# A change to a kernel

A Trainium2 kernel in raw Bass. Each change is traced through the code before it is run; then its result is given, and at the end why.

## The inputs

From the reference program:

~~~python
D_MODEL = 1024
BATCH = 1
SEQ = 256
DEPTH = 2
DEC_BATCH = 8
DEC_SEQ = 4
PAST_LEN = 1024
PAGE_SIZE = 128
HEAD_DIM = 64
ROT_DIM = HEAD_DIM // 4
ROPE_THETA = 500000.0
EPS = 1e-6
BLK = 128
NEG = -1e30
H_A = 8
Q_LORA = 384
KV_LORA = 256
NOPE_A = 64
ROPE_A = 32
V_A = 64
MLA_SCALE = (NOPE_A + ROPE_A) ** -0.5
H_B = 8
DIL_PATTERNS = ((128, 1), (512, 4), (2048, 16))
B_WINDOW = 2048
H_C = 16
KV_C = 4
C_WINDOW = 128
F_DENSE = 2816
N_EXPERTS = 8
TOP_K = 2
F_EXPERT = 3584
N_AB = (DEPTH + 1) // 2
N_C = DEPTH // 2
OFF_KV = Q_LORA
OFF_KR = Q_LORA + KV_LORA
OFF_B = Q_LORA + KV_LORA + ROPE_A
D_IN_AB = OFF_B + 3 * H_B * HEAD_DIM
D_CAT_AB = H_A * V_A + H_B * HEAD_DIM
D_QKV_C = (H_C + 2 * KV_C) * HEAD_DIM
kernel_name = 'hybrid_mla_dilated_swa_sink_moe_step'
F32 = jnp.float32
~~~

The reference program's inputs, by name, type and shape:

~~~text
x_prompt: float32 [1, 256, 1024]
x_sample: float32 [8, 4, 1024]
c_prompt: float32 [1, 1024]
c_sample: float32 [8, 1024]
cache_mla_ckv: float32 [1, 80, 128, 256]
cache_mla_krope: float32 [1, 80, 128, 32]
cache_b_k: float32 [1, 8, 1024, 8, 64]
cache_b_v: float32 [1, 8, 1024, 8, 64]
cache_c_k: float32 [1, 8, 128, 4, 64]
cache_c_v: float32 [1, 8, 128, 4, 64]
page_table: int32 [8, 8]
w_ada: float32 [2, 1024, 6144]
b_ada: float32 [2, 6144]
g_pre_mix: float32 [2, 1024]
g_post_mix: float32 [2, 1024]
g_pre_ffn: float32 [2, 1024]
g_post_ffn: float32 [2, 1024]
w_in_ab: float32 [1, 1024, 2208]
g_q_a: float32 [1, 384]
w_q_b: float32 [1, 384, 768]
g_kv_a: float32 [1, 256]
w_kv_b: float32 [1, 256, 8, 128]
w_out_ab: float32 [1, 1024, 1024]
w_ffd_in: float32 [1, 1024, 5632]
w_ffd_out: float32 [1, 2816, 1024]
w_qkv_c: float32 [1, 1024, 1536]
sinks_c: float32 [1, 16]
w_out_c: float32 [1, 1024, 1024]
w_router: float32 [1, 1024, 8]
b_router: float32 [1, 8]
w_moe_in: float32 [1, 8, 1024, 7168]
w_moe_out: float32 [1, 8, 3584, 1024]
~~~

## The kernel

This version passes the check below. Parts that the changes do not touch are left out, as marked.

~~~python
from contextlib import ExitStack
import numpy as np
import concourse.bass as bass
from concourse import mybir
F32 = mybir.dt.float32
I32 = mybir.dt.int32
U32 = mybir.dt.uint32
ALU = mybir.AluOpType
ACT = mybir.ActivationFunctionType
AX_X = mybir.AxisListType.X
D, P, KD = 1024, 128, 8
NTP, NB, TS = 256, 8, 4
NS = NB * TS
NT = NTP + NS
# ... lines 15 to 17 left out
QL, KV, NOPE, RA, HA, HD = 384, 256, 64, 32, 8, 64
HC, GC = 16, 4
FD, NE, FE = 2816, 8, 3584
NFD, NFE = FD // P, FE // P
CB = 32
NT_ADA = 2
WA = 512 // NT_ADA
NA1 = 12
# ... lines 26 to 48 left out
def shape_constants():
# ... lines 50 to 53 left out
    c[:, C_UP:C_UP + 128] = np.triu(np.ones((P, P)), 1)
# ... lines 55 to 58 left out
    for half, at in ((RA // 2, C_RA), (HD // 8, C_RB)):
# ... lines 60 to 95 left out
def ring_plan():
    plan = [("ada0", j, 1) for j in range(12)]
    plan += [("in_ab", j, 1) for j in range(5)]
    plan += [("q_b", 0, 1)]
# ... lines 100 to 120 stand in the diff
        i = n if n < NSLOT else min(range(NSLOT), key=lambda i: done[holds[i]])
        before[n] = None if n < NSLOT else at[holds[i]]
        holds[i] = (kind, j)
        total[i] += 16 * dmas
        at[(kind, j)], slot[(kind, j)], arrived[n] = n, i, total[i]
    return plan, at, slot, before, arrived
# ... lines 127 to 136 left out
def build(nc, t_in, t_out):
    plan, at, slot, before, arrived = ring_plan()
# ... lines 139 to 146 left out
    with ctx:
        def sb(name, shape, dt=F32):
            return ctx.enter_context(nc.sbuf_tensor(name, shape, dt))
        def sem(name):
            return ctx.enter_context(nc.semaphore(name))
# ... lines 152 to 158 left out
        rinv_rstd = sb("rinv_rstd", [P, 2 * NT])
        rinv, rstd = rinv_rstd[:, 0:NT], rinv_rstd[:, NT:2 * NT]
        mod = sb("mod", [P, 2, 48, 9])
        coef = sb("coef", [P, 4, KD, 9])
        cst = sb("cst", [P, NCST])
        gqkv = sb("gqkv", [P, QL + KV])
        vecT = sb("vecT", [P, 160])
        csT = sb("csT", [P, KD, CB])
# ... lines 167 to 179 left out
        sq = work[:, 4608:6912].rearrange("p (k n) -> p k n", k=KD)
# ... lines 181 to 215 left out
        kpad = qkT[:, 2880:3904].rearrange("p (g n) -> p g n", g=GC)
        wukT = mixview(2048).rearrange("p (h c) -> p h c", h=HA)
        kcT_c = wukT.rearrange("p h c -> p (h c)").rearrange("p (b j n) -> p b j n", b=NB, j=2)
        kvb = mixview(2048).rearrange("p (c n) -> p c n", c=2)
# ... lines 220 to 225 stand in the diff
        probsT = mixview(768).rearrange("p (b n) -> p b n", b=2)
        qbd = mixview(1024)
        qbd0 = qbd.rearrange("p (j b n) -> p j b n", b=NB, j=4)
        qbd1 = qbd.rearrange("p (b j n) -> p b j n", b=NB, j=2)
# ... lines 230 to 242 left out
        sil = [gqkv[:, 0:256], gqkv[:, 256:512]]
# ... lines 244 to 265 left out
        ps = ctx.enter_context(nc.psum_tensor("ps", [P, 8 * 512], F32))
        def bank(i, n=512, at_=0, rows=P):
            return ps[0:rows, 512 * i + at_:512 * i + at_ + n]
        ident = cst[:, C_ID:C_ID + 128]
        ones = cst[:, C_ONE:C_ONE + 128]
# ... lines 271 to 277 left out
        sq_done, sq_added, stat_done, std_done = sem("squares_done"), sem("squares_added"), sem("sums_done"), sem("std_done")
        h_part, h_done, x_upd = sem("h_before_shift"), sem("h_done"), sem("x_updated")
        ada_done, ada_row, ada_tp, ada_add = sem("ada_done"), sem("ada_rows_copied"), sem("ada_transposed"), sem("ada_added")
# ... lines 281 to 347 left out
        def t_copies(engine, copy, act, t0, t1):
            for t in range(t0, t1):
                if by_act(t) == act:
                    dst, r0, r1, n = t_dst[t]
                    engine.wait_ge(t_done, t + 1)
                    copy(dst, ps[r0:r1, 512 * (4 + t % 4):512 * (4 + t % 4) + n]).then_inc(t_cpA if act else t_cpV, 1)
# ... lines 354 to 382 left out
        def chunk(kind, j, off, n):
            return ring[:, slot_of(kind, j), off:off + n]
        @block.sync
        def _(sp):
# ... lines 387 to 397 left out
            def ada0():
# ... lines 399 to 402 left out
                with sp.Fori(1, 3) as i:
                    for q in range(4):
                        sp.wait_ge(ada_done, 4 * i + (q - 3))
# ... lines 406 to 413 left out
            def put(kind, j):
# ... lines 415 to 419 left out
                if kind == "in_ab":
                    c0, w = ((0, 384), (384, 288), (672, 512), (1184, 512), (1696, 512))[j]
                    sp.dma_start(chunk(kind, j, 0, 8 * w).rearrange("p (k m) -> p k m", k=KD),
                                 t_in["w_in_ab"][0].rearrange("(k p) m -> p k m", p=P)[:, :, c0:c0 + w]).then_inc(s, 16)
# ... lines 424 to 429 left out
                elif kind in ("bk", "bv"):
                    src = t_in["cache_b_k" if kind == "bk" else "cache_b_v"][0, 4 * (j // 3):4 * (j // 3) + 4].rearrange("b s h d -> b s (h d)")
                    c = j % 3
                    if c < 2:
                        sp.dma_start(chunk(kind, j, 0, 4096).rearrange("p (b n) -> p b n", b=4),
                                     src[:, 512:1024, :].rearrange("b (p i) n -> p b (i n)", i=4)[:, :, 1024 * c:1024 * c + 1024]).then_inc(s, 16)
                    else:
                        for b in range(4):
                            sp.dma_start(chunk(kind, j, 512 * b, 512),
                                         src[b, 0:512, :].rearrange("(g r) n -> g r n", r=16)[:, 0:4, :]).then_inc(s, 16)
# ... lines 440 to 475 left out
            def expert_loads(it, e):
                def put_in(j, g):
                    src = wi[:, bass.ds(e, 1), :, g * FE + 512 * j:g * FE + 512 * j + 512].rearrange("p a k m -> p (a k) m")
                    c = 2 * j + g
                    sp.dma_start(wslot(c).rearrange("p (k m) -> p k m", k=KD), src).then_inc(e_in[c % NMSLOT], 16)
                def put_out(q):
                    src = wo[:, bass.ds(e, 1), 4 * q:4 * q + 4, :].rearrange("p a f m -> p (a f) m")
                    sp.dma_start(wslot(q).rearrange("p (f m) -> p f m", f=4), src).then_inc(e_in[q], 16)
# ... lines 484 to 512 left out
        def _(gp):
            nc.gpsimd.memset(wukT[64:128, :, :], 0.0).then_inc(w_zero, 1)
            gp.dma_start(ptab[:, :], t_in["page_table"].rearrange("b g -> (b g)").rearrange("(a n) -> a n", a=1)).then_inc(s_pt, 16)
            gp.dma_start(gqkv[:, 0:QL], t_in["g_q_a"].broadcast_to([P, QL])).then_inc(s_ld, 16)
            gp.dma_start(gqkv[:, QL:QL + KV], t_in["g_kv_a"].broadcast_to([P, KV])).then_inc(s_ld, 16)
# ... lines 518 to 524 left out
            def store(dst, src, s):
                gp.dma_start(dst, src).then_inc(s, 16)
# ... lines 527 to 564 left out
        def _(pe):
            mm, tp = nc.tensor.matmul, nc.tensor.transpose
            def landed(kind, j):
                pe.wait_ge(s_in[slot_of(kind, j)], arrived[at[(kind, j)]])
            def sums(n):
                if n % 2 or n == 0:
                    pe.wait_ge(sq_added, (n + 1) // 2 + 1)
                    mm(bank(7, NT), ones, sq[:, 0, :], start=True, stop=True).then_inc(stat_done, 1)
                    return
                for k in range(KD):
                    pe.wait_ge(sq_done, 8 * n + k + 1)
                    last = mm(bank(7, NT), ones, sq[:, k, :], start=(k == 0), stop=(k == KD - 1))
                last.then_inc(stat_done, 1)
            def ada_rows(w, b, before_last=None):
# ... lines 579 to 584 left out
                last.then_inc(ada_done, 1)
            def ada_turn(b, rows):
# ... lines 587 to 589 left out
                last.then_inc(ada_tp, 1)
            def ada0():
                def can_turn(i, q, first):
                    pe.wait_ge(ada_row, 4 * i + (q + 1))
                    if q >= 2 or not first:
                        pe.wait_ge(ada_add, 4 * i + (q - 1))
                def turn(q):
                    ada_turn(6 + q % 2, mrow[0][q % 2])
                def round_(i, first):
                    for q in range(4):
                        pe.wait_ge(s_in[q], 16 * i + 16)
                        if q >= 2 or not first:
                            pe.wait_ge(ada_row, 4 * i + (q - 1))
# ... lines 603 to 627 left out
            for k in range(KD):
                if k >= 2:
                    pe.wait_ge(x_cp, k - 1)
                for t, (t0, n) in enumerate(TILES):
                    last = tp(bank(k % 2, n, t0), xtok[0:n, t, 128 * k:128 * k + 128], ident[0:n, 0:n])
                last.then_inc(x_tp, 1)
            pe.wait_ge(c_silu, 1)
            for k in range(KD):
                last = tp(bank(2, 9, 9 * k), cstok[:, 128 * k:128 * k + 128], ident[0:9, 0:9])
            pe.wait_ge(s_ldm, 5 * 16)
            tp(bank(3, 96), vecA, ident[0:96, 0:96])
            tp(bank(3, 64, 96), vecB, ident[0:64, 0:64]).then_inc(c_tp, 1)
            sums(0)
# ... lines 641 to 648 left out
            pe.wait_ge(ada_add, 12)
            for hp in range(4):
                b = t_bank()
                for q in range(4):
                    h, c = 2 * hp + q // 2, q % 2
                    last = tp(bank(b, 128, 128 * q, 64), kvb[:, c, 128 * h:128 * h + 64], ident)
                last.then_inc(t_done, 1)
                nt += 1
            def sample_rows(b, x, w, width, k, nk):
                for g, c0, c in pieces(width):
                    last = mm(piece(b, g, c), x, w[:, c0:c0 + c], start=(k == 0), stop=(k == nk - 1))
                return last
            nz = 0
            for j, w in enumerate((384, 288, 512, 512, 512)):
                landed("in_ab", j)
                wt = chunk("in_ab", j, 0, 8 * w).rearrange("p (k m) -> p k m", k=KD)
                for t, (t0, n) in enumerate(TILES):
# ... lines 666 to 676 left out
            def tp_tiles(src, m):
                nonlocal nt
                b = t_bank()
                for t, (t0, n) in enumerate(TILES):
                    last = tp(bank(b, n, t0, m), src(t, n), ident[0:n, 0:n])
# ... lines 682 to 690 left out
            landed("q_b", 0)
            copied(pe, T_CKV - 1)
            wt = chunk("q_b", 0, 0, 2304).rearrange("p (k m) -> p k m", k=3)
# ... lines 694 to 724 left out
            def key_turn(s, i):
                g = s // 2
                if GROUPS[s] == "B":
                    landed("bk", 3 * g + i // 2)
                else:
                    landed("mla", 2 * g + i // 4)
# ... lines 731 to 737 stand in the diff
                    if n >= 3:
                        pe.wait_ge(kt_cp[(n - 3) % 2], (n - 3) // 2 + 1)
                    if GROUPS[s] == "B":
                        off = 1024 * f + 512 * (i % 2) if i < 4 else 512 * f
                        for j in range(4):
                            last = tp(bank(bk, 128, 128 * j), chunk("bk", 3 * g + i // 2, off + 128 * j, 128), ident)
                    elif f < 2:
                        for q in range(4):
                            last = tp(bank(bk, 128, 128 * q), chunk("mla", 2 * g + i // 4, 1024 * (i % 4) + 512 * f + 128 * q, 128), ident)
                    else:
                        last = tp(bank(bk, 128), krb[:, 128 * i:128 * i + 128], ident)
                    last.then_inc(kt_tp[n % 2], 1)
            def key_scores(s, i):
# ... lines 751 to 757 left out
                c0 = 128 * i
                steps = 4 if GROUPS[s] == "B" else 3
                for j in range(steps):
                    for b in range(4):
                        if GROUPS[s] == "B":
                            q, k = qbd0[:, j, 4 * g + b, :], kb[:, 512 * b + 128 * j:512 * b + 128 * j + 128]
                        elif j < 2:
# ... lines 765 to 767 left out
                        last = mm(ps[32 * b:32 * b + 32, c0:c0 + 128], q, k, start=(j == 0), stop=(j == steps - 1))
# ... lines 769 to 784 left out
            def group_turn(s):
                pe.wait_ge(s_ex, s + 1)
                for q in range(KT_OF[s]):
                    tp(bank(6 + q // 4, 128, 128 * (q % 4)), s_scores[:, 128 * q:128 * q + 128], ident)
                w = s_width(s)
                tp(bank(1, 128, 0, 32), s_scores[:, w:w + 32], ident).then_inc(s_tp, 1)
            def group_values(s, part):
# ... lines 792 to 795 left out
                for q in range(4 * part, min(4 * part + 4, KT_OF[s])):
                    if GROUPS[s] == "B":
                        landed("bv", 3 * g + q // 2)
                    for b in range(4):
                        if GROUPS[s] == "B":
                            v = chunk("bv", 3 * g + q // 2, 1024 * b + 512 * (q % 2) if q < 4 else 512 * b, 512)
                        else:
                            v = chunk("mla", 2 * g + q // 4, 1024 * (q % 4) + 256 * b, 256)
                        last = mm(ps[32 * b:32 * b + 32, 0:w], pT[:, 128 * q + 32 * b:128 * q + 32 * b + 32], v,
# ... lines 805 to 807 left out
                if part:
                    v = z_v[0:NS, 2, :] if GROUPS[s] == "B" else z_ckv[0:NS, 2, :]
                    k0 = s_width(s)
                    mm(bank(0, w), pT[0:NS, k0:k0 + 128], v, start=False, stop=True, skip_group_check=True).then_inc(s_o, 1)
            def group_rows_turn(s):
                pe.wait_ge(s_oc, s + 1)
                for j in range(out_width(s) // 128):
                    last = tp(bank(1, 128, 128 * j), s_scores[:, 128 * j:128 * j + 128], ident)
                last.then_inc(s_ot, 1)
            def unit_scores(u):
# ... lines 818 to 820 left out
                elif u >= NU0 + 4:
                    pe.wait_ge(sc_cp, u - 3)
                if kind in ("Ap", "Bp", "Cp"):
                    for qt, (c0, nk) in enumerate(((0, 128), (128, 256))):
                        q0 = 128 * qt
                        out = bank(score_bank(u), nk, c0)
# ... lines 827 to 830 left out
                        elif kind == "Bp":
# ... lines 832 to 836 left out
                else:
                    keys = kcT_c[:, i, :, :]
                    for c0, n, kk, k0 in ((0, 128, keys, 0), (128, 32, kT1, NTP)):
                        for j in range(2):
                            last = mm(bank(score_bank(u), n, c0, 64), qbd1[:, i, j, :], kk[:, j, k0:k0 + n], start=(j == 0), stop=(j == 1))
                last.then_inc(sc_done, 1)
            def unit_transposes(u):
# ... lines 844 to 852 left out
                if n == 128:
                    for q in range(3):
                        last = tp(bank(b, 128, 128 * (q if q == 0 else 1 + (q - 1))), sc[:, 128 * q:128 * q + 128], ident)
                else:
                    nk = ktiles_of[kind]
                    for q in range(nk):
                        last = tp(bank(b, n, n * q), sc[0:n, 128 * q:128 * q + 128], ident[0:n, 0:n])
                    last = tp(bank(b, n, n * nk, 32), sc[0:n, 128 * nk:128 * nk + 32], ident[0:n, 0:n])
                last.then_inc(pt_tp, 1)
            def unit_pv(u):
# ... lines 863 to 866 left out
                elif u >= NU0:
# ... lines 868 to 875 left out
                elif kind in ("Bp", "Cp"):
# ... lines 877 to 880 left out
                    out = ps[r:r + m, out_bank(u) * 512:out_bank(u) * 512 + 256]
# ... lines 882 to 884 left out
                else:
                    for j in range(2):
                        mm(bank(out_bank(u), 64, 64 * j), chunk("c_cache", 0, 2048 + 256 * i + 128 * j, 128), pT[:, 0:64], start=True, stop=False)
# ... lines 888 to 890 left out
            def ada1_rows(j):
                landed("ada1", j)
                if j:
                    pe.wait_ge(ada_add, 12 + j)
                ada_rows(chunk("ada1", j, 0, 4096).rearrange("p (k m) -> p k m", k=KD), 5)
# ... lines 896 to 901 stand in the diff
                key_turn(0, 1)
                for s in range(4):
                    for i in range(KT_OF[s]):
                        if 1 <= i < KT_OF[s] - 1:
                            key_turn(s, i + 1)
                        key_scores(s, i)
# ... lines 908 to 920 stand in the diff
                        new_scores(s + 1)
                    unit_transposes(u + 3)
                    group_values(s, 0)
# ... lines 924 to 930 left out
            def attention1():
                kt_n = [NFILL // 2, NFILL // 2]
                landed("c_cache", 0)
                for b in range(NB):
                    par = b % 2
                    pe.wait_ge(kt_cp[par], kt_n[par])
                    for j in range(2):
                        last = tp(bank(7 - par, 128, 128 * j), chunk("c_cache", 0, 256 * b + 128 * j, 128), ident)
# ... lines 939 to 952 left out
            for h in range(HA):
# ... lines 954 to 956 left out
                for c in range(2):
                    last = mm(ps[r:r + 64, 512 * (h % 4):512 * (h % 4) + NT], kvb[:, c, 128 * h + 64:128 * h + 128],
                              qlT[:, c, h, :], start=(c == 0), stop=(c == 1))
                last.then_inc(oa_done, 1)
# ... lines 961 to 968 stand in the diff
                for fb in range(2):
                    f = 2 * j + fb
                    if f >= 2:
                        pe.wait_ge(act_done, f - 1)
                    for g in range(2):
                        for k in range(KD):
                            if f == 0 and g == 0:
                                pe.wait_ge(h_done, 8 + k + 1)
# ... lines 977 to 986 stand in the diff
                for t, (t0, n) in enumerate(TILES):
                    if nz >= 19:
                        pe.wait_ge(z_cp, nz - 3)
                    for k in range(KD):
                        if nz == 15:
                            pe.wait_ge(h_done, 16 + k + 1)
                        if n < P:
                            last = sample_rows(nz % 4, hT[:, k, t0:t0 + n], wt[:, k, :], 512, k, KD)
                        else:
# ... lines 996 to 1001 stand in the diff
                tp_tiles(lambda t, n: z_c[0:n, t, 128 * k:128 * k + 128], 128)
            pe.wait_ge(z_rdy, 11)
            for k in range(2):
# ... lines 1005 to 1009 left out
            mm(bank(3, 4), ident, ones[:, 0:4], start=True, stop=True).then_inc(e_o, 4)
            linear_out(2, "out_c", 4, KD, oT)
            mm(bank(3, 4), ident, ones[:, 0:4], start=True, stop=True).then_inc(e_o, 2)
            sums(5)
            sums(6)
            for t, (t0, n) in enumerate(TILES):
# ... lines 1016 to 1020 left out
            for t, (t0, n) in enumerate(TILES):
                for kk in range(2):
# ... lines 1023 to 1025 left out
                    for k in range(4):
                        last = tp(bank(4 + i % 2, 128, 128 * k, n), hT[:, 4 * kk + k, t0:t0 + n], ident)
                    last.then_inc(htok_tp, 1)
            pe.wait_ge(msk_done, 1)
            for t in range(3):
                for tt in range(t + 1):
                    last = mm(bank(1, 8, 8 * t), cst[:, C_UP:C_UP + 128] if tt == t else ones, mask[:, tt, :],
                              start=(tt == 0), stop=(tt == t))
            for tt in range(3):
                last = mm(bank(1, 8, 24), ones, mask[:, tt, :], start=(tt == 0), stop=(tt == 2))
            last.then_inc(pos_done, 1)
            def gather(idx, tokens_ready=False):
                pe.wait_ge(e_pick, idx)
                for k in range(KD):
                    for t, (t0, n) in enumerate(TILES):
# ... lines 1041 to 1045 left out
            def turn_choice(it, wide):
                pe.wait_ge(e_add, NE * it + 2)
                for b, c0, c in ((5, 0, P), (6, P, EXTRA)) if wide else ((5, CAP, P),):
                    for t, (t0, n) in enumerate(TILES):
                        tp(bank(b, n, t0, c), pick[0:n, t, c0:c0 + c], ident[0:n, 0:n])
                    for t, (t0, n) in enumerate(TILES):
                        last = mm(bank(b, 1, 300, c), pick[:, t, c0:c0 + c], cur[:, 1, t:t + 1], start=(t == 0), stop=(t == 2))
# ... lines 1053 to 1055 left out
            def act_turn(it, j):
# ... lines 1057 to 1059 left out
                for i in range(2):
                    last = tp(bank(4, 128, 128 * i), act_a[:, j, 128 * i:128 * i + 128], ident)
                last.then_inc(e_t, 1)
            def narrow_in(it, j, g, w):
# ... lines 1064 to 1066 left out
                for k in range(KD):
                    for a in range(2):
                        last = mm(ps[64 * a:64 * a + 64, 512 * b + 256 * g:512 * b + 256 * g + 256], hsel[:, k, 0:NARROW],
# ... lines 1070 to 1076 left out
            def wide_in(it, j, i, w):
# ... lines 1078 to 1082 left out
                for g in range(2):
# ... lines 1084 to 1088 left out
                    elif i == 3:
                        last.then_inc(e_g, 1)
                    elif i == 0 and j:
# ... lines 1092 to 1140 left out
            def combine(it, wide):
                pe.wait_ge(e_ocA, it + 1)
                pe.wait_ge(e_ocV, it + 1)
                for i, k in enumerate((0, 4, 1, 5, 2, 6, 3, 7)):
# ... lines 1145 to 1148 left out
                    c0 = 128 * (k % 4)
# ... lines 1150 to 1200 left out
        def _(act):
            def fn(out, in_, f, **kw):
                return nc.scalar.activation(out, in_, f, **kw)
            def fn_copy(out, in_):
                return fn(out, in_, ACT.Copy)
            def std(n):
                act.wait_ge(stat_done, n + 1)
                fn(rstd[:, :], bank(7, NT), ACT.Sqrt, scale=1.0 / D, bias=cst[:, C_EPS:C_EPS + 1]).then_inc(std_done, 1)
            def add_shift(n, l, w):
                for k in range(KD):
                    act.wait_ge(h_part, 9 * n + k + 2)
                    fn(hT[:, k, 0:NTP], hT[:, k, 0:NTP], ACT.Identity, bias=mod[:, l, 24 * w + k, 0:1]).then_inc(h_done, 1)
            def f_out(L, n):
                for k in range(KD):
                    act.wait_ge(f_done, 8 * L + k + 1)
                    fn(sq[:, k, :], bank(4 + k % 2, NT), ACT.Square).then_inc(sq_done, 1)
                    fn(fT[:, k, :], bank(4 + k % 2, NT), ACT.Copy).then_inc(f_cp, 1)
                std(n)
            def x_squares(m):
                for k in range(KD):
                    act.wait_ge(x_upd, 8 * m + k + 1)
                    fn(sq[:, k, :], xT[:, k, :], ACT.Square).then_inc(sq_done, 1)
# ... lines 1223 to 1225 left out
            for k in range(KD):
                act.wait_ge(x_tp, k + 1)
                fn(sq[:, k, :], bank(k % 2, NT), ACT.Square).then_inc(sq_done, 1)
                fn(xT[:, k, :], bank(k % 2, NT), ACT.Copy).then_inc(x_cp, 1)
            std(0)
            for j in range(12):
                act.wait_ge(ada_done, j + 1)
                if j >= 2:
                    act.wait_ge(ada_tp, j - 1)
                fn(mrow[0][j % 2], bank(4 + j % 2, WA, 0, CB * NT_ADA), ACT.Copy).then_inc(ada_row, 1)
# ... lines 1236 to 1238 left out
            for j, w in enumerate((384, 288, 512, 512, 512)):
# ... lines 1240 to 1272 left out
                if j < 2:
                    act.wait_ge(z_cp, nz)
                    for t, (t0, n) in enumerate(TILES):
# ... lines 1276 to 1312 left out
            def group_out(s):
# ... lines 1314 to 1319 left out
                else:
                    for r in range(2):
                        for j in range(4):
                            src = ps[64 * r:64 * r + 64, 512 + 128 * j:640 + 128 * j].rearrange("p (b h t) -> p b h t", b=4, t=TS)
                            last = fn(oT[64 * r:64 * r + 64, 4 + j, tok:tok + 16].rearrange("p (b t) -> p b t", t=TS),
                                      src[:, :, 2 * j + r, :], ACT.Copy)
# ... lines 1326 to 1355 left out
            def unit_out(u):
# ... lines 1357 to 1361 left out
                elif kind == "Bp":
                    r = 64 * (i % 2)
                    last = fn(oT[r:r + 64, 4 + i // 2, 0:256], ps[r:r + 64, 2048:2304], ACT.Copy)
                elif kind == "Cp":
                    g = i // 4
                    r = 64 * (g % 2)
                    last = fn(oT[r:r + 64, 4 * (g // 2) + i % 4, 0:256], ps[r:r + 64, 512 * out_bank(u):512 * out_bank(u) + 256], ACT.Copy)
                else:
                    for r in range(2):
                        for j in range(2):
                            c0 = 512 * out_bank(u) + 64 * j + 16 * (2 * j + r)
                            last = fn(oT[64 * r:64 * r + 64, 4 * j:4 * j + 4, tok:tok + TS],
                                      ps[64 * r:64 * r + 64, c0:c0 + 16].rearrange("p (r t) -> p r t", t=TS), ACT.Copy)
                last.then_inc(pv_cp, 1)
            def ada1_copy(j):
# ... lines 1377 to 1382 stand in the diff
                for s in range(4):
                    for i in range(2, KT_OF[s]):
                        key_copies(s, i)
# ... lines 1386 to 1397 stand in the diff
                    unit_out(u + 3)
                    if s < 3:
                        key_copies(s + 1, 0)
                    group_rows(s)
# ... lines 1402 to 1419 left out
            for h in range(0, HA, 2):
                act.wait_ge(oa_done, h + 1)
                fn(oT[0:64, h // 2, :], ps[0:64, 512 * (h % 4):512 * (h % 4) + NT], ACT.Copy).then_inc(oa_cp[0], 1)
            f_out(0, 1)
            x_squares(0)
            add_shift(1, 0, 1)
            for f in range(NFD):
                act.wait_ge(gu_done, f + 1)
# ... lines 1428 to 1433 stand in the diff
            for j in range(3):
                for t, (t0, n) in enumerate(TILES):
                    act.wait_ge(z_done, nz + 1)
# ... lines 1437 to 1439 left out
                    if n < P:
                        for g, c0, c in pieces(512):
# ... lines 1442 to 1444 left out
                            else:
                                last = fn(out[:, c0:c0 + c], piece(nz % 4, g, c), ACT.Copy)
                        last.then_inc(z_cp, 1)
                    else:
                        src = bank(nz % 4)
                        if j < 2:
# ... lines 1451 to 1456 stand in the diff
            x_squares(2)
            add_shift(3, 1, 1)
            act.wait_ge(s_out1, 4 * 16)
            for t, (t0, n) in enumerate(TILES):
# ... lines 1461 to 1470 left out
            def expert(it, p_):
                for j in range(FCH):
                    if j == 3:
                        act.wait_ge(e_ptp, it + 1)
                        for w, c in enumerate((P, EXTRA)):
# ... lines 1476 to 1478 left out
                    for i, b in enumerate(E_BANK[j % 2]):
# ... lines 1480 to 1506 left out
            for k in range(KD):
                fn(sq[:, k, :], fT[:, k, :], ACT.Square).then_inc(sq_done, 1)
# ... lines 1509 to 1515 left out
        def _(dve):
            V = nc.vector
            nv = [0]
            def link(ins):
                nv[0] += 1
                ins.then_inc(chain_v, 1)
                dve.wait_ge(chain_v, nv[0])
            def sample(t, k0=0, k1=KD):
                return t[:, k0:k1, NTP:NT].rearrange("p k (b t) -> p k b t", t=TS)
            def per_batch(t):
                return t[:, :, 1:9].unsqueeze(3).broadcast_to([P, KD, NB, TS])
            def pre_norm(n, l, w):
                sh = mod[:, l, 24 * w:24 * w + 8, :]
                if n:
                    dve.wait_ge(x_upd, 4 * n)
                else:
                    dve.wait_ge(x_cp, KD)
                link(V.tensor_tensor(sample(hT), sample(xT), per_batch(coef[:, 2 * w, :, :]), ALU.mult))
                dve.wait_ge(std_done, n + 1)
                link(V.reciprocal(rinv[:, :], rstd[:, :]))
                link(V.tensor_tensor(sample(hT), sample(hT), sample_rinv(), ALU.mult))
                V.tensor_tensor(sample(hT), sample(hT), per_batch(sh), ALU.add).then_inc(h_part, 1)
                for k in range(KD):
                    V.scalar_tensor_tensor(out=hT[:, k, 0:NTP], in0=xT[:, k, 0:NTP], scalar=coef[:, 2 * w, k, 0:1],
                                           in1=rinv[:, 0:NTP], op0=ALU.mult, op1=ALU.mult).then_inc(h_part, 1)
            def sample_rinv():
                return rinv[:, NTP:NT].rearrange("p (b t) -> p b t", t=TS).unsqueeze(1).broadcast_to([P, KD, NB, TS])
            def add_square(n, k):
                if k == 0:
                    return
                dve.wait_ge(sq_done, 8 * n + k + 1)
                ins = V.tensor_tensor(sq[:, 0, :], sq[:, 0, :], sq[:, k, :], ALU.add)
                if k < KD - 1:
                    link(ins)
                else:
                    ins.then_inc(sq_added, 1)
            def post_norm(n, m, w):
                g = coef[:, 2 * w + 1, :, :]
                for k in range(KD):
                    if m == 3:
                        dve.wait_ge(sq_done, 8 * n + k + 1)
# ... lines 1557 to 1563 left out
                link(last)
                dve.wait_ge(std_done, n + 1)
                link(V.reciprocal(rinv[:, :], rstd[:, :]))
# ... lines 1567 to 1571 left out
                for k in range(KD):
                    if k + 1 < KD:
                        scaled(k + 1)
                    dve.wait_ge(chain_v, base + k + 1)
# ... lines 1576 to 1583 stand in the diff
                        if name == "pre":
                            V.scalar_tensor_tensor(out=coef[:, 2 * w, :, :], in0=src, scalar=1.0, in1=g, op0=ALU.add, op1=ALU.mult)
                        else:
                            last = V.tensor_tensor(coef[:, 2 * w + 1, :, :], src, g, ALU.mult)
                link(last)
            def rope(x, n, heads, half, tab, ta, tb, done=None, value=0):
# ... lines 1590 to 1594 left out
                link(V.tensor_tensor(tb[:, :, half:2 * half], x[:, :, 0:half], s2, ALU.mult))
                last = V.tensor_tensor(x[:, :, 0:2 * half], ta, tb, ALU.add)
                if done is None:
                    link(last)
                else:
                    last.then_inc(done, 1)
                    dve.wait_ge(done, value)
# ... lines 1602 to 1605 left out
            def turned(b):
                return bank(b, 512 // P * CB).rearrange("p (m g c) -> p g m c", m=WA // P, g=NT_ADA)[:, :, :, 0:9]
            def by_tile(x):
                return x.rearrange("p (g m) c -> p g m c", g=NT_ADA)
            V.memset(csT[:, :, 9:CB], 0.0).then_inc(c_cp, 1)
# ... lines 1611 to 1613 left out
            V.tensor_copy(csT[:, :, 0:9], bank(2, 72).rearrange("p (k c) -> p k c", c=9)).then_inc(c_cp, 1)
            link(V.tensor_copy(vecT[:, :], bank(3, 160)))
            V.memset(z_kr[:, :, 0:64], 0.0)
            link(V.memset(qbd, 0.0))
            with dve.Fori(0, 3) as i:
                for q in range(4):
                    dve.wait_ge(ada_tp, 4 * i + (q + 1))
                    V.tensor_tensor(by_tile(mod[:, 0, bass.ds(16 * i + 4 * q, 4), :]), turned(6 + q % 2),
                                    by_tile(vecT[:, bass.ds(16 * i + 4 * q, 4)].unsqueeze(2).broadcast_to([P, 4, 9])),
                                    ALU.add).then_inc(ada_add, 1)
            dve.wait_ge(s_ld, 8 * 16)
            V.tensor_scalar(nsinks[:, :], sinks[:, :], -1.0, None, ALU.mult)
            link(V.tensor_scalar(nsinkr[:, :], sinkr[:, :], -1.0, None, ALU.mult))
            dve.wait_ge(ada_add, 12)
            coefficients(0)
            pre_norm(0, 0, 0)
            for j, (zz, width, g0) in enumerate(((z_qa, QL, 0), (z_ckv, KV, QL))):
                dve.wait_ge(qn_rdy, j + 1)
                for t, (t0, n) in enumerate(TILES):
                    last = V.reciprocal(ss[0:n, t, 4 + j:5 + j], ss[0:n, t, 2 + j:3 + j])
                link(last)
                if j == 1:
                    for t, (t0, n) in enumerate(TILES):
# ... lines 1637 to 1639 left out
                for t, (t0, n) in enumerate(TILES):
                    last = V.scalar_tensor_tensor(out=zz[0:n, t, :], in0=zz[0:n, t, :], scalar=ss[0:n, t, 4 + j:5 + j],
                                                  in1=gqkv[0:n, g0:g0 + width], op0=ALU.mult, op1=ALU.mult)
# ... lines 1643 to 1645 left out
            for t, (t0, n) in enumerate(TILES):
                ta, tb = rope_tmp(rtmp2, n, 16, 16)
                rope(z_qk[0:n, t, :].rearrange("p (h d) -> p h d", h=16), n, 16, 8, cst[:, C_RB + 32 * t:C_RB + 32 * t + 32], ta, tb, z_rdy, 3 + t)
            for t, (t0, n) in enumerate(TILES):
# ... lines 1650 to 1661 left out
            V.memset(gqkv[:, 256:512], 0.0)
# ... lines 1663 to 1686 left out
            def group_new(s):
# ... lines 1688 to 1692 left out
                V.scalar_tensor_tensor(out=s_scores[:, w:w + 32], in0=bank(2, 32, 384), scalar=scale,
                                       in1=msk[:, m0 + 32 * g:m0 + 32 * g + 32], op0=ALU.mult, op1=ALU.add).then_inc(s_ncp, 1)
            def group_half(s, half):
                w0, w1 = (0, 512) if half == 0 else (512, s_width(s))
                dve.wait_ge(k_used, KT_AT[s] + w1 // 128)
                if s and half == 0:
                    dve.wait_ge(s_ot, s)
                src = bank(half, w1 - w0)
                if GROUPS[s] == "A":
                    link(V.tensor_scalar(s_scores[:, w0:w1], src, MLA_SCALE, None, ALU.mult))
                else:
                    link(V.scalar_tensor_tensor(out=s_scores[:, w0:w1], in0=src, scalar=HD_SCALE, in1=msk[:, M_SB + w0:M_SB + w1],
                                                op0=ALU.mult, op1=ALU.add))
# ... lines 1706 to 1715 left out
            def unit_max(u):
# ... lines 1717 to 1722 left out
                elif u < NU0 and u >= 2:
                    dve.wait_ge(pt_tp, u - 1)
                scale = MLA_SCALE if kind[0] == "A" else HD_SCALE
                def masked(out, src, m):
                    return V.scalar_tensor_tensor(out=out, in0=src, scalar=scale, in1=m, op0=ALU.mult, op1=ALU.add)
# ... lines 1728 to 1738 left out
                if n == 128:
                    V.tensor_reduce(nm[:, 0:1], sc[:, 0:128], AX_X, ALU.max, negate=True)
                    last = V.tensor_reduce(nm[:, 1:2], sc[:, 128:384], AX_X, ALU.max, negate=True)
                    if kind == "Cp":
                        link(last)
                        last = V.tensor_scalar(nm[:, 0:2], nm[:, 0:2], nsinks[:, i:i + 1], None, ALU.min)
                else:
                    last = V.tensor_reduce(nm[0:n, 0:1], sc[0:n, 0:w], AX_X, ALU.max, negate=True)
                    if kind == "Cs":
                        link(last)
                        last = V.tensor_scalar(nm[0:n, 0:1], nm[0:n, 0:1], nsinkr[:, :], None, ALU.min)
                last.then_inc(mx_done, 1)
            def unit_probs(u):
# ... lines 1752 to 1757 left out
                if kind[0] == "C":
                    link(V.tensor_tensor(ls[0:n, 0:nh], ls[0:n, 0:nh], ls[0:n, 2:2 + nh], ALU.add))
                link(V.reciprocal(r[0:n, 0:nh], ls[0:n, 0:nh]))
# ... lines 1761 to 1763 left out
                else:
                    w = 128 * ktiles_of[kind] + 32
                    V.tensor_scalar(sc[0:n, 0:w], sc[0:n, 0:w], r[0:n, 0:1], None, ALU.mult).then_inc(pr_done, 1)
            def ada1_add(j):
# ... lines 1768 to 1773 stand in the diff
                key_copies(0, 1)
                for s in range(4):
                    for i in range(2, KT_OF[s]):
                        key_copies(s, i)
# ... lines 1778 to 1780 left out
                    group_max(s)
                    u = 4 * s
                    unit_max(u)
                    group_sum(s)
# ... lines 1785 to 1791 stand in the diff
                        group_new(s + 1)
                        key_copies(s + 1, 0)
                        key_copies(s + 1, 1)
            def attention1():
# ... lines 1796 to 1805 left out
                        unit_max(u + 3)
            attention0()
            for h in range(1, HA, 2):
                dve.wait_ge(oa_done, h + 1)
# ... lines 1810 to 1823 stand in the diff
                    ta, tb = rope_tmp(rtmp2, n, heads, 16)
                    rope(z_c[0:n, t, c0:c0 + 64 * heads].rearrange("p (h d) -> p h d", h=heads), n, heads, 8,
                         cst[:, C_RB + 32 * t:C_RB + 32 * t + 32], ta, tb, z_rdy, z0 + t)
            t_copies(dve, V.tensor_copy, False, T_1, len(t_dst))
            copied(dve, len(t_dst) - 1)
            link(V.memset(kpad, 0.0))
# ... lines 1830 to 1839 left out
            pre_norm(6, 1, 1)
# ... lines 1841 to 1848 left out
            link(V.memset(fT, 0.0))
            dve.wait_ge(lg_done, 1)
            for t, (t0, n) in enumerate(TILES):
                last = V.tensor_tensor(logit[0:n, t, :], bank(0, 8, 8 * t, n), brout[0:n, :], ALU.add)
            link(last)
            for t, (t0, n) in enumerate(TILES):
                last = V.max(top[0:n, t, :], logit[0:n, t, :])
            link(last)
            for t, (t0, n) in enumerate(TILES):
# ... lines 1858 to 1861 left out
            for t, (t0, n) in enumerate(TILES):
                last = V.tensor_copy(topf[0:n, t, :], topi[0:n, t, 0:2])
            link(last)
            for t, (t0, n) in enumerate(TILES):
                for w in range(2):
                    last = V.tensor_scalar(oh[0:n, w, t, :], cst[0:n, C_I8:C_I8 + 8], topf[0:n, t, w:w + 1], None, ALU.is_equal)
            link(last)
            V.tensor_tensor(mask, oh[:, 0, :, :], oh[:, 1, :, :], ALU.add).then_inc(msk_done, 1)
            dve.wait_ge(ge_done, 1)
            link(V.tensor_scalar(gate[:, :, 2:3], gate[:, :, 1:2], 1.0, None, ALU.add))
            link(V.reciprocal(gate[:, :, 2:3], gate[:, :, 2:3]))
            link(V.tensor_tensor(gate[:, :, 3:4], gate[:, :, 2:3], gate[:, :, 1:2], ALU.mult))
            for w in range(2):
                last = V.tensor_tensor(oh[:, w, :, :], oh[:, w, :, :], gate[:, :, 2 + w:3 + w].broadcast_to([P, 3, NE]), ALU.mult)
            link(last)
            link(V.tensor_tensor(gates[:, 0:NE, :].rearrange("p n t -> p t n"), oh[:, 0, :, :], oh[:, 1, :, :], ALU.add))
            dve.wait_ge(msk_done, 1)
            dve.wait_ge(pos_done, 1)
            link(V.scalar_tensor_tensor(out=pm_t, in0=bank(1, 24).rearrange("p (t n) -> p t n", t=3), scalar=1.0, in1=mask,
                                        op0=ALU.add, op1=ALU.mult))
            link(V.tensor_scalar(posm[:, 0:NE, :].rearrange("p n t -> p t n"), pm_t, -1.0, None, ALU.add))
            link(V.tensor_reduce(passes, bank(1, 8, 24), AX_X, ALU.max))
# ... lines 1884 to 1886 left out
            link(V.memset(cnt[:, 0:1], 0.0))
            link(V.tensor_reduce(passes, cnt[:, 1:MAXPASS + 1], AX_X, ALU.add))
# ... lines 1889 to 1907 left out
            def expert(it, e, p_, base):
# ... lines 1909 to 1911 left out
                for j in range(FCH):
# ... lines 1913 to 1916 left out
                    for i, b in enumerate(E_BANK[j % 2]):
# ... lines 1918 to 1929 left out
                for i, k in enumerate((0, 4, 1, 5, 2, 6, 3, 7)):
                    dve.wait_ge(e_cb, NE * it + (i + 1))
                    V.tensor_tensor(fT[:, k, :], bank((5, 6, 7)[i % 3], NT), fT[:, k, :], ALU.add).then_inc(e_add, 1)
# ... lines 1933 to 1970 left out
def kernel(**inputs):
# ... lines 1972 to 1976 left out
    for name, a in [(n, inputs[n]) for n in _INS] + [("cst", cst), ("msk", msk)]:
        a = np.ascontiguousarray(a)
        arrays[f"in_{name}"] = a
        t_in[name] = nc.dram_tensor(f"in_{name}", a.shape, mybir.dt.from_np(a.dtype), kind="ExternalInput").ap()
# ... lines 1981 to 1985 left out
~~~

## The check

Each version is built for the chip and then run in the instruction-level simulator with its race detector on. The run must end, and the outputs must be finite and agree with the reference within bounds. A version can fail by a data race, a semaphore race, a deadlock, NaN or inf, wrong values, a read of memory that it has not written, or a refusal by the build. The simulator fills memory that was never written with NaN and refuses most reads of bytes that still belong to an earlier tile.

## Change 1, to the kernel above

~~~diff
--- before.py
+++ after.py
@@ -100,21 +100,23 @@
     for g in range(2):
         bk = [("bk", 3 * g + c, (1, 1, 4)[c]) for c in range(3)]
         bv = [("bv", 3 * g + c, (1, 1, 4)[c]) for c in range(3)]
-        ada = [("ada1", 6 * g + j, 1) for j in range(6)]
+        ada = [("ada1", 6 * g + j, 1) for j in range(6 if g == 0 else 0)]
         mla = [("mla", 2 * g + a, 16) for a in range(2)]
         plan += bk + ada[0:2] + mla[0:1] + ada[2:3] + mla[1:2] + bv + ada[3:6]
     plan += [("out_ab", j, 1) for j in range(2)]
+    plan += [("ada1", j, 1) for j in range(6, 9)]
     plan += [("ffd_in", j, 2) for j in range(11)]
     plan += [("ffd_out", j, 1) for j in range(8)]
+    plan += [("ada1", j, 1) for j in range(9, 12)]
     plan += [("qkv_c", j, 1) for j in range(3)]
     plan += [("c_cache", 0, 2)]
     plan += [("out_c", j, 4) for j in range(2)]
     order = plan[:18]
     for g in range(2):
-        order += [("bk", 3 * g + c, 0) for c in range(3)] + [("ada1", 6 * g + j, 0) for j in range(3)]
-        order += [("bv", 3 * g + c, 0) for c in range(3)] + [("ada1", 6 * g + j, 0) for j in range(3, 6)]
+        order += [("bk", 3 * g + c, 0) for c in range(3)] + [("ada1", j, 0) for j in range(3 if g == 0 else 0)]
+        order += [("bv", 3 * g + c, 0) for c in range(3)] + [("ada1", j, 0) for j in range(3, 6 if g == 0 else 3)]
         order += [("mla", 2 * g + a, 0) for a in range(2)]
-    done = {k: n for n, k in enumerate((x[0], x[1]) for x in order + plan[-27:])}
+    done = {k: n for n, k in enumerate((x[0], x[1]) for x in order + plan[-33:])}
     at, slot, before, arrived, total = {}, {}, {}, {}, [0] * NSLOT
     holds = [None] * NSLOT
     for n, (kind, j, dmas) in enumerate(plan):
@@ -220,6 +222,7 @@
         scores = mixview(2112).rearrange("p (b n) -> p b n", b=2)
         mrow = [[scores[0:CB * NT_ADA, i, 0:WA] for i in range(2)],
                 [gqkv[0:CB * NT_ADA, 0:WA], rinv_rstd[0:CB * NT_ADA, 0:WA]]]
+        late_row = [gqkv[0:64, 0:256], gqkv[0:64, 256:512], rinv_rstd[0:64, 0:256]]
         s_scores = scores.rearrange("p b n -> p (b n)")[:, 0:1056]
         kbuf = [z[:, 0:2048], wukT.rearrange("p h c -> p (h c)")]
         qbdr = gqkv[:, 256:512].rearrange("p (g n) -> p g n", g=2)
@@ -731,7 +734,7 @@
                     if i == 0:
                         pe.wait_ge(s_kr, 512 * (g + 1))
                 if i == 0 and s:
-                    pe.wait_ge(ada_add, 12 + 3 * s)
+                    pe.wait_ge(ada_add, 12 + min(3 * s, 6))
                 for f in range(FILLS[s]):
                     n = FILL_AT[s] + FILLS[s] * i + f
                     bk = 5 + n % 3
@@ -896,6 +899,39 @@
             def ada1_turn(j):
                 pe.wait_ge(ada_row, 13 + j)
                 ada_turn(5, mrow[1][j % 2])
+            def late_rows(j, k0, k1):
+                if k0 == 0:
+                    landed("ada1", j)
+                    if j % 3 == 0:
+                        pe.wait_ge(ada_add, 12 + j)
+                w = chunk("ada1", j, 0, 4096).rearrange("p (k m) -> p k m", k=KD)
+                r0, c0 = 64 * (j % 3 // 2), 3072 + WA * (j % 3 % 2)
+                for k in range(k0, k1):
+                    for g in range(NT_ADA):
+                        last = mm(ps[r0 + CB * g:r0 + CB * g + CB, c0:c0 + WA], csT[:, k, :], w[:, k, WA * g:WA * g + WA],
+                                  start=(k == 0), stop=(k == KD - 1))
+                if k1 == KD:
+                    last.then_inc(ada_done, 1)
+            def late_turns(j0):
+                pe.wait_ge(ada_row, 12 + j0 + 3)
+                for j in range(j0, j0 + 3):
+                    i = j - j0
+                    for m in range(WA // P):
+                        last = tp(bank(6, 64, 128 * i + 64 * m), late_row[i][:, 128 * m:128 * m + 128], ident[0:64, 0:64])
+                    last.then_inc(ada_tp, 1)
+            def sums_and_late(n, j0):
+                late_rows(j0, 0, 3)
+                sums(n)
+                late_rows(j0, 3, KD)
+                late_rows(j0 + 1, 0, 4)
+                for k in range(KD):
+                    pe.wait_ge(sq_done, 8 * (n + 1) + k + 1)
+                    last = mm(bank(7, NT), ones, sq[:, k, :], start=(k == 0), stop=(k == KD - 1))
+                    if k == KD - 1:
+                        last.then_inc(stat_done, 1)
+                    elif k % 2 == 0:
+                        late_rows(j0 + 1, 4 + k // 2, 5 + k // 2)
+                late_rows(j0 + 2, 0, KD)
             def attention0():
                 new_scores(0)
                 key_turn(0, 0)
@@ -908,13 +944,15 @@
                     u = 4 * s
                     pe.wait_ge(s_ncp, s + 1)
                     unit_scores(u)
-                    ada1_rows(3 * s)
+                    if s < 2:
+                        ada1_rows(3 * s)
                     for j in range(3):
                         unit_scores(u + j + 1)
                         unit_transposes(u + j)
                         unit_pv(u + j)
-                        ada1_turn(3 * s + j)
-                        if j < 2:
+                        if s < 2:
+                            ada1_turn(3 * s + j)
+                        if s < 2 and j < 2:
                             ada1_rows(3 * s + j + 1)
                     group_turn(s)
                     if s < 3:
@@ -961,8 +999,7 @@
             for par in range(2):
                 pe.wait_ge(oa_cp[par], 4)
             linear_out(0, "out_ab", 4, KD, oT)
-            sums(1)
-            sums(2)
+            sums_and_late(1, 6)
             for j in range(11):
                 landed("ffd_in", j)
                 w = chunk("ffd_in", j, 0, 4096).rearrange("p (g k m) -> p g k m", g=2, k=KD)
@@ -977,10 +1014,11 @@
                             last = mm(bank(2 * (f % 2) + g, NT), w[:, g, k, 128 * fb:128 * fb + 128], hT[:, k, :],
                                       start=(k == 0), stop=(k == KD - 1))
                     last.then_inc(gu_done, 1)
+                    if f == 5:
+                        late_turns(6)
             pe.wait_ge(act_done, NFD)
             linear_out(1, "ffd_out", 1, 22, actd)
-            sums(3)
-            sums(4)
+            sums_and_late(3, 9)
             for j in range(3):
                 landed("qkv_c", j)
                 wt = chunk("qkv_c", j, 0, 4096).rearrange("p (k m) -> p k m", k=KD)
@@ -996,6 +1034,9 @@
                             last = mm(bank(nz % 4), hT[:, k, t0:t0 + n], wt[:, k, :], start=(k == 0), stop=(k == KD - 1))
                     last.then_inc(z_done, 1)
                     nz += 1
+                if j == 1:
+                    late_turns(9)
+            pe.wait_ge(ada_add, 12 + NA1)
             mm(bank(7, 4), ident, ones[:, 0:4], start=True, stop=True).then_inc(e_o, 1)
             pe.wait_ge(z_rdy, 8)
             for k in range(8):
@@ -1377,6 +1418,11 @@
                 act.wait_ge(ada_done, 13 + j)
                 act.wait_ge(ada_tp, 11 + j)
                 fn(mrow[1][j % 2], bank(5, WA, 0, CB * NT_ADA), ACT.Copy).then_inc(ada_row, 1)
+            def late_copy(j):
+                act.wait_ge(ada_done, 13 + j)
+                i = j % 3
+                r0, c0 = 64 * (i // 2), 3072 + WA * (i % 2)
+                fn(late_row[i], ps[r0:r0 + 64, c0:c0 + WA], ACT.Copy).then_inc(ada_row, 1)
             def attention0():
                 key_copies(0, 0)
                 key_copies(0, 1)
@@ -1386,12 +1432,13 @@
                     group_exp(s)
                     u = 4 * s
                     unit_exp(u)
-                    ada1_copy(3 * s)
+                    if s < 2:
+                        ada1_copy(3 * s)
                     for j in range(3):
                         unit_copies(u + j)
                         unit_exp(u + j + 1)
                         unit_out(u + j)
-                        if j < 2:
+                        if s < 2 and j < 2:
                             ada1_copy(3 * s + j + 1)
                     group_turn_copies(s)
                     unit_copies(u + 3)
@@ -1428,6 +1475,8 @@
                 if f:
                     act.wait_ge(act_done, f)
                 fn(silu_d, bank(2 * (f % 2), NT), ACT.Silu).then_inc(si_done, 1)
+                if f < 3:
+                    late_copy(6 + f)
             f_out(1, 3)
             x_squares(1)
             add_shift(2, 1, 0)
@@ -1451,6 +1500,8 @@
                             src = src.rearrange("p (a r d) -> p a r d", a=2, r=4)
                         fn(out, src, ACT.Copy).then_inc(z_cp, 1)
                     nz += 1
+                    if j == 0:
+                        late_copy(9 + t)
             t_copies(act, fn_copy, True, T_1, len(t_dst))
             attention1()
             f_out(2, 5)
@@ -1576,8 +1627,8 @@
                     V.tensor_tensor(xT[:, k, :], xT[:, k, :], fT[:, k, :], ALU.add).then_inc(x_upd, 1)
             def ada_bias(l, m0, m):
                 return vecT[:, 48 * l + m0:48 * l + m0 + m].unsqueeze(2).broadcast_to([P, m, 9])
-            def coefficients(l):
-                for w in range(2):
+            def coefficients(l, w0=0, w1=2):
+                for w in range(w0, w1):
                     for i, (name, blk) in enumerate((("pre", 8), ("post", 16))):
                         g = vecT[:, 96 + 32 * w + 16 * i + 8 * l:96 + 32 * w + 16 * i + 8 * l + 8].unsqueeze(2).broadcast_to([P, 8, 9])
                         src = mod[:, l, 24 * w + blk:24 * w + blk + 8, :]
@@ -1768,6 +1819,11 @@
                 dve.wait_ge(ada_tp, 13 + j)
                 V.tensor_tensor(by_tile(mod[:, 1, 4 * j:4 * j + 4, :]), turned(5), by_tile(ada_bias(1, 4 * j, 4)),
                                 ALU.add).then_inc(ada_add, 1)
+            def late_add(j):
+                dve.wait_ge(ada_tp, 12 + j // 3 * 3 + 3)
+                src = bank(6, 128, 128 * (j % 3)).rearrange("p (m g c) -> p g m c", m=WA // P, g=NT_ADA)[:, :, :, 0:9]
+                V.tensor_tensor(by_tile(mod[:, 1, 4 * j:4 * j + 4, :]), src, by_tile(ada_bias(1, 4 * j, 4)),
+                                ALU.add).then_inc(ada_add, 1)
             def attention0():
                 group_new(0)
                 key_copies(0, 0)
@@ -1785,7 +1841,8 @@
                     unit_probs(u)
                     for j in range(3):
                         unit_max(u + j + 1)
-                        ada1_add(3 * s + j)
+                        if s < 2:
+                            ada1_add(3 * s + j)
                         unit_probs(u + j + 1)
                     group_turn_copies(s)
                     if s < 3:
@@ -1810,14 +1867,21 @@
                 V.tensor_copy(oT[64:128, h // 2, :], ps[64:128, 512 * (h % 4):512 * (h % 4) + NT]).then_inc(oa_cp[1], 1)
             post_norm(1, 0, 0)
             pre_norm(2, 0, 1)
+            dve.wait_ge(ada_add, 12 + 6)
             for f in range(NFD):
+                if f == 9:
+                    coefficients(1, 0, 1)
+                    link(V.memset(qbd, 0.0))
+                if 6 <= f < 9:
+                    late_add(f)
                 dve.wait_ge(si_done, f + 1)
                 V.tensor_tensor(actd[:, f, :], bank(2 * (f % 2) + 1, NT), silu_d, ALU.mult).then_inc(act_done, 1)
             post_norm(3, 1, 1)
-            link(V.memset(qbd, 0.0))
+            pre_norm(4, 1, 0)
+            for j in range(9, 12):
+                late_add(j)
             dve.wait_ge(ada_add, 12 + NA1)
-            coefficients(1)
-            pre_norm(4, 1, 0)
+            coefficients(1, 1, 2)
             for (c0, heads), cps, z0 in (((0, 16), 21, 6), ((1024, 4), 24, 9)):
                 dve.wait_ge(z_cp, cps)
                 for t, (t0, n) in enumerate(TILES):
~~~

### Trace

1. Inventory of the hunks.
- `ring_plan`: `ada1` 6..8 move behind `out_ab`, 9..11 behind `ffd_out`; `order` and the tail length (27 to 33) follow.
- `late_row`: three 64x256 views, two in `gqkv`, one in `rinv_rstd` (the `rinv` columns).
- `key_turn`: the `ada_add` wait is capped at 18.
- PE: `late_rows`, `late_turns`, `sums_and_late` (banks 6 and 7); attention keeps `ada1` only for s<2; `late_turns(6)` after f=5, `late_turns(9)` after `qkv_c` j=1, then a wait for `ada_add` 24.
- ACT: `late_copy` at f=0..2 and after the three j=0 tiles.
- DVE: `late_add`, split `coefficients`, `qbd` memset at f=9, `pre_norm(4)` moved ahead of the last adds.

2. Ring tail. New tail: 2+3+11+8+3+3+1+2 = 33, matching `plan[-33:]`. `order` covers `ada1` 0..5 with g=0 only, so every key is in `done`. The `ada0` loop (`s_in[q]`, `16*i+16`, q in 0..3) implies four slots.

3. Can a load wait for something consumed after it? By hand: after g=0 the slots are s0 ada5, s1 mla1, s2 ada4, s3 mla0. Then bk3→s2, bk4→s0, bk5→s3 (after mla0), mla2→s1 (mla1), mla3→s2 (bk3), bv3→s0 (bk4), bv4→s3 (bk5), bv5→s0 (bv3), out_ab0→s3 (bv4), out_ab1→s0 (bv5), ada6→s1 (mla2), ada7→s2 (mla3), ada8→s3 (out_ab0), ffd_in0→s0 (out_ab1), then cyclic. Each victim is consumed before its replacement is needed: bv3 needs nothing beyond bv4 for its part 0, and mla2 is resident before group 3's keys. In the tail ada9 (index 19 from ffd_in0) replaces ffd_out4, qkv_c0 replaces ffd_out7, c_cache replaces ada11. No cycle.

4. Slots at the end. In the old plan qkv_c2, c_cache, out_c0, out_c1 end in s1, s2, s3, s0; now in s0, s1, s2, s3. The experts reuse weight slots through `wslot(c)`, gated by `e_o` increments 1, 4, 2. Is `wslot` derived from `slot` or fixed? Its definition is left out; this stays unsettled. The release waits inside `put` are left out too, but every victim kind was already a victim of some load.

5. `late_rows` geometry. j%3=0: rows 0..63, columns 3072..3327; 1: rows 0..63, 3328..3583; 2: rows 64..127, 3072..3327. All in bank 6. Does one group's `start` destroy another's sum? The Trainium skill says a first matmul clears has_written bits, not data, over bank x quadrant. j0 runs k=0..2, then `sums(n)` in bank 7, then k=3..7 before j0+1 starts. j0+1 is k=0..3 and then 4,5,6,7 at sum steps k=0,2,4,6, interleaved only with bank 7. Groups are closed before the next one opens in a quadrant. `ada_done` is incremented at k1=8, once per j: 18 + 3 = 21, later 24.

6. `sums_and_late` against the old sums. n=1 and n=3 are odd, so `sums(n)` takes the `sq_added` branch. The open-coded part waits `sq_done` 8*(n+1)+k+1, the same as old `sums(2)` and `sums(4)`, and increments `stat_done` at k=7. Counts agree.

7. Bank 6 before j=6: group-turn copies read it in attention 0, and PE has since waited `oa_cp[0]` and `oa_cp[1]` at 4, later in ACT and DVE order. `late_rows(6)` also waits `ada_add` 18; DVE made 12+6 adds. For j=9 the wait is 21, after `late_add(8)`. Closed.

8. Copies. `late_copy(6)` waits `ada_done` 19, and it follows the wait for `gu_done` 1. PE issued all late rows before that, and the Trainium skill has matmuls completing in program order, so ACT reads bank 6 with no PE write in it; FFN matmuls use banks 0..3. `late_turns(6)` waits `ada_row` 21 (12+6+3), all copies done, and then overwrites bank 6. ACT reaches f=2 without needing f=5, so no cycle.

9. Is `late_row[2]` on top of live `rinv`? `late_copy(8)` writes `rinv` columns 0..255 at f=2. `add_shift(1,...)` on ACT waited every `h_part` of `pre_norm(2)`, so DVE has finished reading. `post_norm(3)` rewrites `rinv` after DVE waited `ada_tp` 21, so PE has read it. For j=11 the same holds: `add_shift(2,...)` precedes on ACT, and DVE waits `ada_tp` 24 before any later norm. `gqkv` 0..255 is rewritten at j=9 after `ada_done` 22, behind `late_turns(6)` on PE. Closed.

10. Turns and adds. Each transpose is 64x128 with `ident[0:64, 0:64]`, output 128x64 at 128*i+64*m. `late_add` reads (m g c) = 2x2x32 from 128*(j%3): same layout. Waits: j=6..8 `ada_tp` 21, j=9..11 24. Adds are at f=6..8, after PE's turns at f=5; PE needs only `act_done` 4 there. `late_add` has one PSUM input. `csT` and `vecT` have their own allocations.

11. Coefficients. w=0 needs mod blocks 0..23, which are j=0..5, ready at `ada_add` 18, waited by DVE. At f=9 they overwrite `coef` 0 and 1; layer 0's users are `pre_norm(0)` and `post_norm(1)`, both past. `post_norm(3)` uses index 3, rewritten only by `coefficients(1, 1, 2)` after it. `pre_norm(4)` then reads coef 0 after the link.

12. Second round: PE at `qkv_c` j=1 waits `z_cp` from ACT, which makes its copies without DVE; `late_turns(9)` needs `ada_row` 24, made during j=0. DVE's `late_add` needs PE only to j=1; PE's final wait for 24 protects bank 6 from the next transposes. No cycle.

13. Removed blocks in s=2,3. With them go PE's `ada_row` waits and DVE's `ada_tp` waits. Does bank 5 still have order? Key turns there wait `kt_cp`, and the capped value 18 covers the last add. Whether a unit bank leaned on the removed waits is partly left out; printed waits include `pt_tp`, `sc_cp` in layer 1, and `s_ot`.

14. The `qbd` memset at f=9 runs while `actd` fills. If `mixview(1024)` shared bytes with `actd` or `silu_d`, those would break; the definitions are left out. Layer 0's readers of `qbd` are past, and layer 1's writers come later.

15. Weighing. The printed lines close on counts, banks and cycles. The riskiest new access is `late_copy(8)` into `rinv`, closed by `act.wait_ge(h_part, 9 * n + k + 2)`. What remains is unseen: `wslot` after the slot rotation, and the aliasing of `qbd`. The forecast is a pass.

Verdict before the run: it passes the check (chance of passing: 69 in 100).

### Result

The version passed the check. It also gave the right result on a Trainium2 chip.

## Why change 1 passed

A near version failed with a data race:

~~~text
PsumBankConflict: PSUM bank conflict (core 0): PE WRITE(ps) and the earlier PE WRITE(ps) both use PSUM bank 6, partitions 0-31, and nothing orders them: the earlier instruction is PE instruction #1946 and engine PE is only synchronized with PE instructions through #1910. PSUM collision: two Tensor Engine matmuls from different row tiles (stationary operands at SBUF partitions 0 and 64, tiling mode 64x128) write the same PSUM bank quadrant (partitions 0-127 and 0-127) without ordering. The PE array runs different row tiles of one tiling mode concurrently; on trn2 this is NRT error 1004 (PSUM_COLLISION) at 4 or more fp32 columns per matmul and silently wrong sums at 1-2 columns.
[cut]
~~~

From that version to this one:

~~~diff
--- before.py
+++ after.py
@@ -223,5 +223,5 @@
         mrow = [[scores[0:CB * NT_ADA, i, 0:WA] for i in range(2)],
                 [gqkv[0:CB * NT_ADA, 0:WA], rinv_rstd[0:CB * NT_ADA, 0:WA]]]
-        late_row = [gqkv[0:64, 0:256], gqkv[0:64, 256:512], gqkv[64:128, 0:256]]
+        late_row = [gqkv[0:64, 0:256], gqkv[0:64, 256:512], rinv_rstd[0:64, 0:256]]
         s_scores = scores.rearrange("p b n -> p (b n)")[:, 0:1056]
         kbuf = [z[:, 0:2048], wukT.rearrange("p h c -> p (h c)")]
@@ -917,8 +917,6 @@
                 for j in range(j0, j0 + 3):
                     i = j - j0
-                    r0 = 64 * (i // 2)
                     for m in range(WA // P):
-                        last = tp(bank(6, 64, 128 * i + 64 * m), late_row[i][:, 128 * m:128 * m + 128],
-                                  ident[r0:r0 + 64, r0:r0 + 64])
+                        last = tp(bank(6, 64, 128 * i + 64 * m), late_row[i][:, 128 * m:128 * m + 128], ident[0:64, 0:64])
                     last.then_inc(ada_tp, 1)
             def sums_and_late(n, j0):
@@ -1823,5 +1821,5 @@
                                 ALU.add).then_inc(ada_add, 1)
             def late_add(j):
-                dve.wait_ge(ada_tp, 13 + j)
+                dve.wait_ge(ada_tp, 12 + j // 3 * 3 + 3)
                 src = bank(6, 128, 128 * (j % 3)).rearrange("p (m g c) -> p g m c", m=WA // P, g=NT_ADA)[:, :, :, 0:9]
                 V.tensor_tensor(by_tile(mod[:, 1, 4 * j:4 * j + 4, :]), src, by_tile(ada_bias(1, 4 * j, 4)),
~~~

By the diff and the message, the near version broke in `late_turns`. Its six transposes each contract over only 64 partitions and all write bank 6, at `128 * i + 64 * m`.

The deciding rule is in the Trainium skill (PSUM) and in the message. TensorE writes from different row tiles of one tiling mode may not reach the same bank quadrant unordered, and queue order does not prevent it. The row tile follows from where the operands start in SBUF.

In this version every `late_row` entry starts at partition 0, the third being `rinv_rstd[0:64, 0:256]`, and the identity is `ident[0:64, 0:64]`. All six transposes therefore share one row tile.

The near version put the third row at `gqkv[64:128, 0:256]` with `ident[r0:r0 + 64, r0:r0 + 64]`, so `i == 2` ran from partition 64. The message names stationary operands at partitions 0 and 64, mode 64x128, both writing bank 6. The pair is likely a transpose of `i` 0 or 1 against one of `i == 2`; the message gives only #1946 for the earlier one.

Using `rinv` as the third row is safe. ACT's `h_part` waits in `add_shift` precede the copy. DVE passes `late_add`'s wait on `ada_tp`, 21 and then 24, before a later norm writes `rinv`.

The trace in hindsight. The forecast was right. The counts recompute: 33 tail entries, `ada_row` 21, `ada_tp` 21 and 24, `ada_add` 18, 21 and 24, and the slots of steps 3 and 4.

Steps 8 to 10 carried the pass, and step 9 closed the reuse of `rinv`. The trace never asked which row tile each transpose uses: step 10 quoted `ident[0:64, 0:64]` only for shape and layout. It thus missed the risk that the near version shows.

Step 4 (`wslot`), step 13 (unit banks) and step 14 (`qbd` aliasing) rested on left-out lines. The check and the chip run show no failure from them.

To carry over. When several transposes or matmuls with 64-row operands write one PSUM bank, check the start partition of each stationary operand: starts at 0 and 64 are different row tiles, and PE queue order does not keep them apart.
